# A change to a kernel

A Trainium2 kernel in raw Bass. Each change is traced through the code before it is run; then its result is given, and at the end why.

## The inputs

From the reference program:

~~~python
D_MODEL = 1024
BATCH = 1
SEQ = 512
DEPTH = 2
HEAD_DIM = 64
SB_HEADS = 4
MLA_HEADS = 4
RWKV_HEADS = 8
SB_WIDTH = SB_HEADS * HEAD_DIM
MLA_WIDTH = MLA_HEADS * HEAD_DIM
RWKV_WIDTH = RWKV_HEADS * HEAD_DIM
MIX_WIDTH = SB_WIDTH + MLA_WIDTH + RWKV_WIDTH
MLA_Q_LORA = 192
MLA_KV_LORA = 128
MLA_NOPE_DIM = 64
MLA_ROPE_DIM = 32
MLA_V_DIM = HEAD_DIM
ROPE_THETA = 10000.0
RWKV_DECAY_LORA = 64
RWKV_AAA_LORA = 64
RWKV_GATE_LORA = 128
RWKV_GN_EPS = 64e-5
SB_COLS = 3 * SB_WIDTH
MLA_COLS = MLA_Q_LORA + MLA_KV_LORA + MLA_ROPE_DIM
RWKV_COLS = 3 * RWKV_WIDTH + RWKV_DECAY_LORA + RWKV_AAA_LORA + RWKV_GATE_LORA
IN_COLS = SB_COLS + MLA_COLS + RWKV_COLS
D_FF = 2816
CONV_WIDTH = 3
Q_BLOCK = 128
LN_EPS = 1e-5
RMS_EPS = 1e-6
DEEPNORM_ALPHA = (2 * DEPTH) ** 0.25
DEEPNORM_BETA = (8 * DEPTH) ** -0.25
N_MIXERS = 2
N_LAYERS_A = (DEPTH + N_MIXERS - 1) // N_MIXERS
N_LAYERS_B = DEPTH // N_MIXERS
LRU_WIDTH = D_MODEL
LRU_HEADS = 4
CONV_WIDTH_2 = 4
LRU_C = 8.0
def setup_inputs(seed=0):
    out = dict(first_inputs(seed))
    for name, value in second_inputs(seed + 1).items():
        if name != "x":
            out[name + "_2"] = value
    return out
def setup_inputs(seed=0):
    import zlib
    import numpy as np
    out = dict(_drawn_inputs(seed))
    spreads = {}
    factors = {'mla_q_norm': 8.0,
     'mla_kv_norm': 8.0,
     'rwkv_w2': 8.0,
     'rwkv_a0': 7.211,
     'rwkv_k_k': 5.611,
     'rwkv_k_a': 4.78,
     'rwkv_gn_g': 8.0,
     'rwkv_gn_b': 8.0,
     'ffn_conv_b': 8.0,
     'norm_mix_g_2': 3.414,
     'lru_b_y_2': 8.0,
     'lru_b_in_2': 5.911,
     'lru_conv_b_2': 5.516,
     'lru_b_a_2': 8.0,
     'lru_b_x_2': 8.0,
     'lru_b_out_2': 22.199,
     'norm_ffn_g_2': 3.641,
     'pool_scale_2': 4.137}
    for name, (base, spread) in spreads.items():
        noise = np.random.default_rng([zlib.crc32(name.encode()), seed]).standard_normal(out[name].shape)
        drawn = base * np.exp(spread * noise) if base else spread * noise
        out[name] = __import__('jax').numpy.asarray(drawn.astype(out[name].dtype))
    for name, factor in factors.items():
        out[name] = (out[name] * factor).astype(out[name].dtype)
    return out
~~~

## The kernel

This version passes the check below. Parts that the changes do not touch are left out, as marked.

~~~python
from contextlib import ExitStack, contextmanager
import numpy as np
import concourse.bass as bass
from concourse import mybir
F32 = mybir.dt.float32
F32R = mybir.dt.float32r
I32 = mybir.dt.int32
ALU = mybir.AluOpType
ACT = mybir.ActivationFunctionType
AX_X = mybir.AxisListType.X
P = 128
S = 512
D = 1024
KT = D // P
CHUNK = KT * P
BLOCKS = S // P
DEPTH = 2
HD = 64
# ... lines 19 to 28 left out
C_MLA, C_SB, C_WAG = 0, 3, 9
C_UP, C_LORA = 11, 14
C_KRV = (13,) + tuple(range(15, 26))
C_WO = 26
C_FFN = []
# ... lines 34 to 37 left out
LC = _s
# ... lines 39 to 45 left out
XH2, XL2 = 32, 23
def uses_before(s, parity, special, both=()):
    return sum(1 for c in range(s) if c in both or (c % 2 == parity and c not in special))
BOTH1 = tuple(range(C_WO, C_WO + KT))
USES1 = [uses_before(LC, p, SPECIAL1, BOTH1) for p in range(2)]
class Place:
# ... lines 52 to 59 left out
    def bank(self, s, parity):
# ... lines 61 to 73 left out
    at, out = 0, {}
# ... lines 75 to 79 left out
V2, NV2 = columns(VECS2)
# ... lines 81 to 83 left out
VC, NVC = columns(CONSTS)
def constants():
# ... lines 86 to 102 left out
    inv = 1.0 / (np.float32(10000.0) ** (np.arange(0, 32, 2, dtype=np.float32) / np.float32(32)))
# ... lines 104 to 111 left out
def pool_bands():
# ... lines 113 to 116 left out
        for count in (np.full_like(t, win), np.minimum(t + 1, win)):
            out.append(np.where(inside, np.float32(1) / count.astype(np.float32), 0.0) - (t == s))
# ... lines 119 to 125 stand in the diff
    return k - (k > 7)
class Chain:
# ... lines 128 to 132 left out
        wait = self.apart or type(self.eng).wait_ge
# ... lines 134 to 142 left out
def build(nc, x_in, stream, mod_stream, vecs1, vecs2, consts, bands, c_rows, out):
    ctx = ExitStack()
    with ctx:
# ... lines 146 to 148 left out
        def at(name, shape, offset, dt=F32):
# ... lines 150 to 157 left out
        xh_at = top[0]
        xh = sb("xh", [P, KT, S], F32R)
        xl_at = top[0]
        xl = sb("xl", [P, KT, S], F32R)
# ... lines 162 to 164 left out
        cst = sb("cst", [P, NVC])
# ... lines 166 to 168 left out
        pv2 = sb("pv2", [P, NV2])
        cond = sb("cond", [P, D])
        mod = sb("mod", [P, DEPTH, 48])
        small = sb("small", [P, 16, 8])
# ... lines 173 to 180 left out
        norm_sum = at("norm_sum", [P, S], krv_at)
        norm_sq = at("norm_sq", [P, S], krv_at + 2048)
        sq = at("sq", [P, 2, S], krv_at + 4096)
        nt = at("nt", [P, 2, S], krv_at + 12288)
# ... lines 185 to 250 left out
        inv = at("inv", [P, 32, 32], at0)
# ... lines 252 to 275 left out
        shift_h = rg("shift_h", [P, 8], F32R)
        shift_l = rg("shift_l", [P, 8], F32R)
# ... lines 278 to 285 left out
        aux = [ctx.enter_context(nc.psum_tensor(f"aux{i}", [P, S], F32)) for i in range(6)]
        def sem(name):
            return ctx.enter_context(nc.semaphore(name))
        def const(name, rows=slice(0, P), n=None, off=0):
            n = n if n is not None else dict(CONSTS)[name]
            return cst[rows, VC[name] + off:VC[name] + off + n]
        def vec(name, t, rows=slice(0, P)):
            return pv[rows, bass.ds(V1[name] + t, 1)]
        def vec2(name, t):
            return pv2[:, bass.ds(V2[name] + t, 1)]
# ... lines 296 to 305 left out
        bank_free = [sem("bank0_read"), sem("bank1_read")]
        mod_landed = [sem("mod_landed0"), sem("mod_landed1")]
        mod_done, mod_out = sem("mod_done"), sem("mod_out")
        cond_sig, cond_ready = sem("cond_sig"), sem("cond_ready")
        xh_ready, xl_ready = sem("xh_ready"), sem("xl_ready")
        dve_chain, act_chain, pool_chain = sem("dve_chain"), sem("act_chain"), sem("pool_chain")
        sq_ready, sums_tile, sums_pe = sem("sq_ready"), sem("sums_tile"), sem("sums_pe")
        var_ready, sd_ready, stat_ready, rows_pe = (sem("var_ready"), sem("sd_ready"),
                                                    sem("stat_ready"), sem("rows_pe"))
        mean_ready, mean_pe, centred_x = sem("mean_ready"), sem("mean_pe"), sem("centred_x")
        n_mul, n_aff, xl_pool = sem("n_mul"), sem("n_aff"), sem("xl_pool")
# ... lines 317 to 347 left out
        wo_pe, sq_added = sem("wo_pe"), sem("sq_added")
# ... lines 349 to 354 left out
        lam_a, fold_ready = sem("lam_a"), sem("fold_ready")
        xc_ready, ax_read, a_ready = sem("xc_ready"), sem("ax_read"), sem("a_ready")
# ... lines 357 to 360 left out
        band_landed, shift_hi, shift_ready = (sem("band_landed"), sem("shift_hi"),
                                              sem("shift_ready"))
        zshift_pe, zshift_ready = sem("zshift_pe"), sem("zshift_ready")
        z_pe, z_out, pool_pe, sq_pe = sem("z_pe"), sem("z_out"), sem("pool_pe"), sem("sq_pe")
        out_tile, out_done = sem("out_tile"), sem("out_done")
# ... lines 366 to 375 left out
        LORA_BANKS = (aux[4], aux[5], aux[2], aux[3])
# ... lines 377 to 396 left out
        def wait_apart(eng, sem, value):
            eng.wait_ge(sem, value)
            eng.nop(nofuse=True)
        block = ctx.enter_context(nc.Block())
        @block.sync
        def _(sp):
# ... lines 403 to 421 left out
            first = C_FFN[0][0]
            with sp.Fori(0, DEPTH) as layer:
                n0 = layer * LC + 2
# ... lines 425 to 450 left out
        def _(pe):
# ... lines 452 to 487 left out
            def shared_low(tile_at, pool_at):
                def wait(k):
                    if k in POOL_LOW:
                        pe.wait_ge(xl_pool, pool_at + POOL_LOW.index(k) + 1)
                    else:
                        before = sum(1 for t in POOL_LOW if t < k)
                        pe.wait_ge(xl_ready, tile_at + k - before + 1)
                return wait
            def paired(pl, s, q, tile, order, h=xh, l=xl):
                done = []
                for k in order:
                    tile(k)
                    done.append(k)
                    for j in range(2):
                        if len(done) == 1 and len(order) == KT:
                            pe.wait_ge(lo_done, pl.chunk(s + j) + 1)
                            pe.wait_ge(bank_free[j], pl.use(s + j))
                        m = triple(s + j, k, h, l)
                        if len(done) == len(order):
                            m.then_inc(pe_chunk, 1)
                        elif len(order) == KT and k < 4 and set(range(4)) <= set(done):
                            m.then_inc(pe_half, 1)
                for j in range(2):
                    pe.wait_ge(lo_half, 2 * q + j + 1)
                    pe.wait_ge(bank_free[j], pl.use(s + j, 1))
                    for k in range(KT):
                        if k == 4:
                            pe.wait_ge(lo_done, pl.chunk(s + j, 1) + 1)
                        m = triple(s + j, k, h, l)
                    m.then_inc(pe_chunk, 1)
# ... lines 518 to 522 left out
            def section(pl, s, count, h, l, tiles=KT, tile_sem=None, tile_at=0):
                for j in range(2):
                    dense(pl, s + j, 0, h, l, tiles, tile_sem if j == 0 else None, tile_at)
                if count > 2:
# ... lines 527 to 535 stand in the diff
            def rows(bank, n):
                for t in range(BLOCKS):
                    m = pe.matmul(bank[:, t * P:(t + 1) * P],
                                  stat[:, n, t:t + 1].to_broadcast([P, P]),
                                  const("ident"), start=True, stop=True)
# ... lines 541 to 551 stand in the diff
                for n, _, last in parts:
                    if n == 0:
                        pe.wait_ge(bank_free[1], tail)
                    else:
                        pe.wait_ge(sq_ready, 8 * k + 8)
                    m = add(n, last, False, True)
                m.then_inc(sums_pe, 1)
                if k == 6:
                    return
                if centred:
                    pe.wait_ge(mean_ready, k + 1)
                    rows(aux[5], 0).then_inc(mean_pe, 1)
                pe.wait_ge(stat_ready, k + 1)
                rows(aux[4], 2).then_inc(rows_pe, 1)
# ... lines 566 to 758 left out
            def inverses(L):
                def product(n, b):
# ... lines 761 to 763 left out
                    for p in range(4):
                        for e in range(2):
                            for c in range(2):
                                r, h = HALVES[c], 2 * p + e
                                first = slice(HD * c, HD * c + 32)
# ... lines 769 to 887 left out
            def group_var(L, b):
                pe.wait_ge(u_read1, L * 4 + min(b + 3, 3) + 1)
                pe.wait_ge(ysq_ready, L * 4 + b + 1)
                pe.matmul(aux[1][:], const("heads"), ysq[:, b % 2, :], start=True,
                          stop=True).then_inc(gv_pe, 1)
            for L in range(DEPTH):
                pl = place1(L)
# ... lines 895 to 901 stand in the diff
                value_tokens(L, pl)
                dense(pl, C_WAG + 1, 0, xh, xl)
                latent_up(L, pl)
                dense(pl, C_KRV[0], 0, xh, xl)
# ... lines 906 to 913 left out
                for e in range(2):
                    pe.wait_ge(bank_free[e], pl.bank(C_WO + 2, e))
# ... lines 916 to 930 left out
                norm_sums(L * 2, pl.bank(C_WO + 8, 1))
                for g, tiles in enumerate(GROUPS1):
# ... lines 933 to 939 stand in the diff
                            tile_at=L * 22 + 8 * g)
                norm_sums(L * 2 + 1, pl.use(C_FFN[2][1] + 7) + 1)
            pl = PLACE2
            H0 = DEPTH * 22
            norm_sums(4)
            arriving(pl, C_IN, 4, KT, in_turn(xl_ready, XL2))
# ... lines 946 to 1057 left out
        def _(act):
            chain = Chain(act, act_chain)
            def prepare(pl, s, i=0, lead=False):
                slot = s % 2
                act.wait_ge(w_landed[slot], pl.landed(s, i))
                if not lead:
                    act.wait_ge(pe_chunk, pl.chunk(s, i) - 1)
                act.activation(wh[:, slot].rearrange("p k m -> p (k m)"), raw[:, slot, :],
                               ACT.Copy).then_inc(hi_done, 1)
            def done(pl, s, i=0, more=True):
                if more:
                    prepare(pl, s + 2, i)
                else:
                    act.wait_ge(pe_chunk, pl.chunk(s, i) + 1)
            def early(pl, s, q):
                for j in range(2):
                    act.wait_ge(w_landed[j], pl.landed(s + j, 1))
                    act.wait_ge(pe_half, 2 * q + j + 1)
                    act.activation(wh[:, j, 0:4].rearrange("p k m -> p (k m)"),
                                   raw[:, j, 0:4 * P], ACT.Copy).then_inc(hi_half, 1)
            def rest(pl, s):
                slot = s % 2
                act.wait_ge(pe_chunk, pl.chunk(s) + 1)
                act.activation(wh[:, slot, 4:8].rearrange("p k m -> p (k m)"),
                               raw[:, slot, 4 * P:8 * P], ACT.Copy).then_inc(hi_done, 1)
            def square(k, m):
                if m == 1:
                    act.wait_ge(sums_pe, k)
                elif m and k in (0, 2):
                    act.wait_ge(sq_added, 3 * k + max(1, m - 2))
                else:
                    act.wait_ge(sums_tile, 7 * norms_summed(k) + max(m + 1, 2))
                act.activation(sq[:, m % 2, :], x[:, m, :], ACT.Square).then_inc(sq_ready, 1)
# ... lines 1091 to 1093 left out
            def norm_stats(k):
                act.wait_ge(var_ready, k + 1)
# ... lines 1096 to 1111 stand in the diff
                split_hi(xh[:, m, :], x[:, m, :])
                if m < 2:
                    prepare(place1(0), m, 0, True)
# ... lines 1115 to 1117 left out
            lam = pv2[:, V2["lam"]:V2["lam"] + 8]
            chain(act.activation(small[:, 0, :], lam, ACT.Abs))
            chain(act.activation(small[:, 0, :], small[:, 0, :], ACT.Exp, scale=-1.0))
            act.activation(small[:, 1, :], small[:, 0, :], ACT.Ln, bias=1.0).then_inc(lam_a, 1)
# ... lines 1122 to 1124 left out
            def projections(L, pl):
                act.wait_ge(vecs_ready, L + 1)
                early(pl, C_MLA, L * 2)
                for j in range(2):
                    rest(pl, C_MLA + j)
                    act.activation(cq[:, j, :], dbank[j][:], ACT.Copy).then_inc(bank_free[j], 1)
                done(pl, C_MLA + 2)
                act.activation(ckv[:], dbank[0][:], ACT.Copy).then_inc(bank_free[0], 1)
# ... lines 1133 to 1190 left out
                for n in range(12):
                    p, src = n % 4, LORA_BANKS[n % 4][:]
# ... lines 1193 to 1200 left out
                    else:
                        if p >= 2:
                            act.wait_ge(cum_ready, L * 4 + p - 1)
                        a = act.activation(decay[:, p % 2, :], src, ACT.Sigmoid,
                                           bias=vec("w0", p))
                    a.then_inc(lora_read, 1)
                done(pl, C_LORA)
            def attention(L, pl):
                def weights(u):
# ... lines 1210 to 1218 left out
                    else:
                        act.wait_ge(mx_ready, L * (NU // 2) + u - NU // 2 + 1)
                        act.activation(keep[:, b, 0:n], z[:, 0:n], ACT.Exp, scale=MLA_SCALE,
                                       bias=small[:, 2, b:b + 1],
# ... lines 1223 to 1276 left out
            def prepare_chunks(L):
                base, i = L * 36, 0
                for upper, lower, mid in ((mtU, bl[:, 1], 0), (nT, lkT, 1)):
                    for b in range(BLOCKS):
                        for e in range(2):
                            act.wait_ge(prep_pe, base + i + 1)
                            src = pairs(aux[i % 6][:])
# ... lines 1284 to 1293 left out
            def scan_chunks(L):
                act.wait_ge(inv_turned, L * 2 + 1)
                halves = XT[:].rearrange("q p (n t) -> q (p n) t", t=HD)
                act.activation(halves[:, :, 0:32], xT32[:], ACT.Copy,
                               scale=const("upper_half")).then_inc(xt_ready, 1)
                act.activation(halves[:, :, 32:64], xT32[:], ACT.Copy,
                               scale=const("lower_half")).then_inc(xt_ready, 1)
# ... lines 1301 to 1356 left out
            def hidden_hi(ready, value, slot_i, j):
                act.wait_ge(ready, value)
                act.activation(hidh[:, slot_i, :], hf[:, j, :], ACT.Copy).then_inc(hidh_ready, 1)
            for L in range(DEPTH):
# ... lines 1361 to 1364 left out
                for m in range(4):
                    mix_part(L, m)
# ... lines 1367 to 1377 stand in the diff
                        t = L * 22 + 8 * g + i
                        if g == i == 0:
# ... lines 1380 to 1382 left out
                        else:
                            done(pl, up, i)
# ... lines 1385 to 1396 left out
                        act.activation(gel[:], cv[:], ACT.Gelu, bias=vec("conv_b", 8 * g + i))\
                           .then_inc(gel_ready, 1)
                    hidden_hi(bank_free[1], pl.use(up + 1, tiles - 1) + 1, tiles - 1, 0)
                    for i in range(KT // 2):
                        for j in range(2):
# ... lines 1402 to 1424 stand in the diff
                act.wait_ge(ua_zero, DEPTH + 1)
                act.activation(ua[:, 3:S + 3], dbank[j][:], ACT.Identity,
                               bias=vec2("b_in", m)).then_inc(bank_free[j], 1)
                act.wait_ge(xc_ready, m + 1)
                act.activation(hidh[:, m, :], xc[:, m, :], ACT.Copy).then_inc(hidh_ready, 1)
# ... lines 1430 to 1437 left out
            def gates(h):
                for o in range(4):
# ... lines 1440 to 1444 left out
                    act.activation(to[m], aux[(4 * h + o) % 6][:], ACT.Sigmoid,
                                   bias=vec2(("b_a", "b_x")[o // 2], m)).then_inc(ax_read, 1)
# ... lines 1447 to 1464 left out
            def gelu(m):
                i, j = m // 2, m % 2
                if m < 4:
                    act.wait_ge(bank_free[j], pl.use(C_Y + j, i) + 1)
                    act.activation(gate[:, m, :], gate[:, m, :], ACT.Gelu_apprx_tanh,
                                   bias=vec2("b_y", m)).then_inc(gate_ready, 1)
                else:
                    act.activation(gate[:, m, :], dbank[j][:], ACT.Gelu_apprx_tanh,
                                   bias=vec2("b_y", m)).then_inc(bank_free[j], 1)
# ... lines 1474 to 1504 left out
            gated_hi_2(7)
# ... lines 1506 to 1515 stand in the diff
                    m = i * 2 + j
                    gated_add(C_OUT + j, i, m, j, lambda m: mod[:, 0, bass.ds(16 + m, 1)],
                              lambda m: small[:, 8, bass.ds(m, 1)], 5)
# ... lines 1519 to 1526 stand in the diff
                        act.wait_ge(hf_ready, t)
# ... lines 1528 to 1530 left out
                    if first:
# ... lines 1532 to 1539 left out
                    def down(i, more):
                        for j in range(2):
# ... lines 1542 to 1547 left out
                            if ahead:
                                act.activation(xh[:, m, :], x[:, m, :], ACT.Copy,
                                               scale=small[:, 9, m:m + 1]).then_inc(xh_ready, 1)
# ... lines 1551 to 1562 left out
            def pool_shift(c):
                act.wait_ge(zshift_pe, c + 1)
                act.activation(z_shift[:, 2 * c:2 * c + 2, :].rearrange("p g o -> p (g o)"),
                               aux[5][:], ACT.Copy).then_inc(zshift_ready, 1)
            def pool_square(m):
# ... lines 1568 to 1570 left out
                act.activation(sq[:, m % 2, :], x[:, m, :], ACT.Square).then_inc(sq_ready, 1)
            pool_shift(0)
            norm_stats(6)
            done(pl, C_POOL)
            pool_shift(1)
            done(pl, C_POOL + 1)
            for m in range(KT):
# ... lines 1578 to 1587 stand in the diff
            tt, stt, ts = dve.tensor_tensor, dve.scalar_tensor_tensor, dve.tensor_scalar
            MUL, ADD, SUB = ALU.mult, ALU.add, ALU.subtract
            def prepare(n, slot):
                dve.wait_ge(hi_done, n + 1)
                tt(wl[:, slot].rearrange("p k m -> p (k m)"), raw[:, slot, :],
                   wh[:, slot].rearrange("p k m -> p (k m)").bitcast(F32), SUB)\
                    .then_inc(lo_done, 1)
            def done(pl, s, i=0, more=True):
                n = pl.chunk(s, i)
                if more:
                    prepare(n + 2, s % 2)
                dve.wait_ge(pe_chunk, n + 1)
# ... lines 1600 to 1611 left out
            def refill(pl, s, i=0, more=True):
                if more:
                    prepare(pl.chunk(s, i) + 2, s % 2)
            def low(dst, src, hi, ready):
                tt(dst, src, hi.bitcast(F32), SUB).then_inc(ready, 1)
            def norm_scale(k, centred, eps):
                dve.wait_ge(sums_pe, k + 1)
                mean, ex2, var, inv = stat[:, 0, 0:4], stat[:, 0, 4:8], stat[:, 1, 0:4], \
                    stat[:, 2, 0:4]
                if centred:
                    ts(stat[:, 0, :], aux[4][:, 0:8], 1.0 / D, None, MUL).then_inc(mean_ready, 1)
                    dve.wait_ge(mean_ready, k + 1)
                    chain(stt(var, mean, -1.0, mean, MUL, MUL))
# ... lines 1625 to 1640 stand in the diff
                dve.wait_ge(rows_pe, k + 1)
                def scale(m):
# ... lines 1643 to 1649 stand in the diff
                        centre(k, m + lead)
                    if m + 1 < KT:
# ... lines 1652 to 1668 stand in the diff
                if m < 2:
                    prepare(m, m)
            dve.wait_ge(in_landed, 32)
            dve.wait_ge(cond_sig, 1)
            tt(cond[:], cond[:], sig_c[:], MUL).then_inc(cond_ready, 1)
# ... lines 1674 to 1833 left out
            def diagonals(L):
                view = mtU[:].rearrange("q p (b n t) -> q p b n t", b=BLOCKS, n=2)
                dst = diag[:].rearrange("q t (p b n) -> q p b n t", p=4, b=BLOCKS)
# ... lines 1837 to 1866 left out
            def scan_chunks(L):
                k0 = L * 4
                halves = XT[:].rearrange("q p (b n t) -> q p b n t", b=BLOCKS, n=2)
                for b in range(BLOCKS):
                    dve.wait_ge(q_pe, k0 + b + 1)
                    dve.wait_ge(xt_ready, L * 2 + 2)
                    dst = halves[:, :, b, :, 32:64]
# ... lines 1874 to 1910 left out
                for b in range(BLOCKS):
# ... lines 1912 to 1916 left out
                    for c in range(2):
                        dve.wait_ge(gz_pe, k * 2 + c + 1)
                        src = pairs(aux[2 + c][:])
# ... lines 1920 to 1948 left out
            def residual(pl, s, i, m, alpha):
                dve.wait_ge(pe_chunk, pl.chunk(s, i) + 1)
                if alpha:
                    stt(x[:, m, :], x[:, m, :], ALPHA, dbank[s % 2][:], MUL, ADD)\
                        .then_inc(bank_free[s % 2], 1)
# ... lines 1954 to 1959 stand in the diff
                attention(L, pl)
                diagonals(L)
                inverses(L)
                for a in range(2):
                    refill(pl, C_WO + a)
                scan_chunks(L)
                for a in range(2, 4):
                    refill(pl, C_WO + a)
                for a in range(4):
                    for e in range(2):
                        if e == 0:
                            dve.wait_ge(wo_pe, L * 8 + 4 + a + 1)
                        else:
# ... lines 1973 to 1979 stand in the diff
                            if m > 2:
# ... lines 1981 to 1988 stand in the diff
                        if g == 2:
                            return
                        m = g * MODS + off + 2 * i + j
                        dve.wait_ge(mod_landed[j], (L * MODS + m // 2 + 1) * 16)
                        dve.tensor_tensor_reduce(mraw[:, j, :], mraw[:, j, :], cond[:], 1.0, 0.0,
                                                 MUL, ADD, mod_col[:, m:m + 1])\
# ... lines 1995 to 1998 left out
                    for i in range(tiles):
# ... lines 2000 to 2020 left out
                        tt(hf[:, 0, :], gel[:], dbank[1][:], MUL).then_inc(bank_free[1], 1)
                        mod_product(0, i, 1)
                    hidden_lo(tiles - 1)
                    for i in range(4):
                        for j in range(2):
                            residual(pl, down + j, i, i * 2 + j, g == 0)
                            refill(pl, down + j, i)
                            mod_product(16, i, j)
# ... lines 2029 to 2054 stand in the diff
                dve.wait_ge(bank_free[j], pl.use(C_IN + j, i) + 1)
                chain(ts(xc[:, m, :], ua[:, 3:S + 3], vec2("conv3", m), vec2("conv_b", m),
                         MUL, ADD))
                chain(stt(xc[:, m, :], ua[:, 2:S + 2], vec2("conv2", m), xc[:, m, :], MUL, ADD))
                chain(stt(xc[:, m, :], ua[:, 1:S + 1], vec2("conv1", m), xc[:, m, :], MUL, ADD))
                stt(xc[:, m, :], ua[:, 0:S], vec2("conv0", m), xc[:, m, :], MUL, ADD)\
                    .then_inc(xc_ready, 1)
# ... lines 2062 to 2129 left out
            for i in range(4):
                for j in range(2):
# ... lines 2132 to 2135 left out
                    tt(x[:, m, :], x[:, m, :], nt[:, j, :], ADD).then_inc(y_add, 1)
                    if i:
# ... lines 2138 to 2144 stand in the diff
                        dve.wait_ge(bank_free[j], pg.use(c0 + j, i) + 1)
                        tt(hf[:, j, :], gel[:], gel[:], MUL).then_inc(hf_ready, 1)
                        dve.wait_ge(hidh_ready, t + hidh0 + 1)
                        low(hidl[:, i * 2 + j, :], hf[:, j, :], hidh[:, i * 2 + j, :],
                            hidl_ready)
                    if first:
# ... lines 2151 to 2158 left out
                    def down(i, more):
                        for j in range(2):
                            m = i * 2 + j
                            dve.wait_ge(pe_chunk, pg.chunk(c0 + 8 + j, i) + 1)
                            stt(x[:, m, :], dbank[j][:], mod[:, lay, bass.ds(40 + m, 1)],
                                x[:, m, :], MUL, ADD).then_inc(bank_free[j], 1)
# ... lines 2165 to 2194 left out
            def token_scale(g):
                dve.wait_ge(zshift_ready, g // 2 + 1)
                for b in range(BLOCKS):
# ... lines 2198 to 2203 left out
                    stt(z_tok[:, g, b, :], ZBANKS[g][b // 2][:, 256 * (b % 2):256 * (b % 2) + 256],
                        stat[:, 2, b:b + 1], z_shift[:, g, :], MUL, ADD).then_inc(z_out, 1)
# ... lines 2206 to 2209 left out
            dve.wait_ge(stat_ready, 7)
# ... lines 2211 to 2215 left out
            refill(pl, C_POOL + 1)
            for m in range(KT):
                pool_add(m)
            ffn2(C_F1, 7, 7, 1, 24, 32, H0 + 16, True)
# ... lines 2220 to 2228 stand in the diff
            for n, s in enumerate((mod_done, mod_done, sums_tile, sums_tile)):
                pool.memset(small[:, 14, n:n + 1], 0.0).then_inc(s, 1)
            pool.wait_ge(in_landed, 32)
            def clear_sums(k, ready, value, centred=False):
                pool.wait_ge(sums_pe, k)
                wait_apart(pool, ready, value)
                if k in (0, 2):
                    chain(pool.memset(norm_sum[:], 0.0))
                    return
# ... lines 2238 to 2246 stand in the diff
                for m in range(KT - 1):
                    pool.wait_ge(sq_ready, 8 * s + m + 1)
                    pool.wait_ge(sums_tile, 7 * norms_summed(s) + m + 2)
                    if s in (0, 2):
                        pool.tensor_tensor(norm_sum[:], norm_sum[:], x[:, m, :], ALU.add)\
                            .then_inc(sums_tile, 1)
                        continue
                    if centred:
                        pool.tensor_tensor(norm_sum[:], norm_sum[:], x[:, m, :], ALU.add)
                    pool.tensor_tensor(norm_sq[:], norm_sq[:], sq[:, m % 2, :], ALU.add)\
                        .then_inc(sums_tile, 1)
# ... lines 2258 to 2263 stand in the diff
                pool.tensor_scalar(one_minus[:, 14:18], pv[:, V1["k_a"]:V1["k_a"] + 4], -1.0, 1.0,
                                   ALU.mult, ALU.add).then_inc(vecs_ready, 1)
# ... lines 2266 to 2306 left out
                def masked(t, b, name, ready):
                    v = t[:, :, block_at(b)].rearrange("q p (n t) -> q p n t", n=2)
                    pool.tensor_tensor(v, v, mask(name), ALU.mult).then_inc(ready, 1)
# ... lines 2310 to 2314 left out
                    masked(bl[:, 1], b, "tri_incl", lb_masked)
                    masked(lkT, b, "tri_incl", lk_masked)
# ... lines 2317 to 2329 stand in the diff
                    for m in (2 * h, 2 * h + 1):
                        pool.tensor_tensor(gx[m], gx[m], xc[:, m, :], ALU.mult)\
                            .then_inc(gx_ready, 1)
            pool.wait_ge(n_aff, 32)
# ... lines 2334 to 2340 stand in the diff
    r = np.zeros((n, a.shape[1]), np.float32)
    part = a[k0:k0 + n]
    r[:part.shape[0]] = part
    return r
# ... lines 2345 to 2415 left out
    at = 0
# ... lines 2417 to 2464 left out
~~~

## The check

Each version is built for the chip and then run in the instruction-level simulator with its race detector on. The run must end, and the outputs must be finite and agree with the reference within bounds. A version can fail by a data race, a semaphore race, a deadlock, NaN or inf, wrong values, a read of memory that it has not written, or a refusal by the build. The simulator fills memory that was never written with NaN and refuses most reads of bytes that still belong to an earlier tile.

## Change 1, to the kernel above

~~~diff
--- before.py
+++ after.py
@@ -119,7 +119,6 @@
     return np.stack(out, 1).astype(np.float32)
 LN_EXP = "natural_log_exp_and_others"
 POOL_LOW = (1, 3, 5)
-LN_ORDER = (0, 2, 1, 4, 3, 6, 5, 7)
 def norms_scaled(k):
     return k - (k > 6)
 def norms_summed(k):
@@ -527,9 +526,9 @@
                     with pe.Fori(1, count // 2) as i:
                         for j in range(2):
                             dense(pl, s + j, i, h, l, tiles)
-            def add(n, src, first, last):
+            def add(n, src, first, last, bank=aux[4]):
                 for t in range(BLOCKS):
-                    m = pe.matmul(aux[4][:, 4 * n + t:4 * n + t + 1],
+                    m = pe.matmul(bank[:, 4 * n + t:4 * n + t + 1],
                                   src[:, t * P:(t + 1) * P], const("ones", n=1),
                                   start=first and t == 0, stop=last, skip_group_check=True)
                 return m
@@ -541,11 +540,37 @@
                 return m
             def norm_sums(k, tail=None, spare=2):
                 centred = tail is not None
+                if k == 4:
+                    for m in range(KT):
+                        pe.wait_ge(sq_ready, 8 * k + m + 1)
+                        add(1, sq[:, m % 2, :], m == 0, m == KT - 1, aux[3])\
+                            .then_inc(sums_tile if m < KT - 1 else sums_pe, 1)
+                    pe.wait_ge(n_mul, 8 * k)
+                    pe.wait_ge(stat_ready, k + 1)
+                    rows(aux[4], 2).then_inc(rows_pe, 1)
+                    for _ in range(spare):
+                        pe.matmul(aux[0][:], const("ident"), cst[:, 0:S], start=True, stop=True)
+                    return
+                if k in (0, 2):
+                    pe.wait_ge(n_mul, 8 * k)
+                    pe.wait_ge(bank_free[1], tail)
+                    add(0, x[:, KT - 1, :], True, False)
+                    pe.wait_ge(sums_tile, 7 * k + 9)
+                    add(0, norm_sum[:], False, True)
+                    pe.wait_ge(sq_added, 3 * k + 6)
+                    add(1, norm_sq[:], False, False)
+                    pe.wait_ge(sq_ready, 8 * k + 8)
+                    add(1, sq[:, 1, :], False, True).then_inc(sums_pe, 1)
+                    pe.wait_ge(mean_ready, k + 1)
+                    rows(aux[5], 0).then_inc(mean_pe, 1)
+                    pe.wait_ge(stat_ready, k + 1)
+                    rows(aux[4], 2).then_inc(rows_pe, 1)
+                    for _ in range(spare):
+                        pe.matmul(aux[0][:], const("ident"), cst[:, 0:S], start=True, stop=True)
+                    return
                 parts = ((0, norm_sum[:], x[:, KT - 1, :]),
                          (1, norm_sq[:], sq[:, 1, :]))[0 if centred else 1:]
                 pe.wait_ge(sums_tile, 7 * norms_summed(k) + 9)
-                if k in (0, 2):
-                    pe.wait_ge(sq_added, 3 * k + 6)
                 pe.wait_ge(n_mul, 8 * norms_scaled(k))
                 for n, most, _ in parts:
                     add(n, most, n == parts[0][0], False)
@@ -895,7 +920,7 @@
                 if L == 0:
                     paired(pl, C_MLA, L * 2, in_turn(xl_ready, 0), range(KT))
                 else:
-                    paired(pl, C_MLA, L * 2, shared_low(13, 3), LN_ORDER)
+                    paired(pl, C_MLA, L * 2, shared_low(13, 3), range(KT))
                 latent_sums(L)
                 for s in range(C_SB + 1, C_WAG + 1):
                     dense(pl, s, 0, xh, xl)
@@ -933,7 +958,7 @@
                     up, down = C_FFN[g]
                     if g == 0:
                         arriving(pl, up, L * 2 + 1, 2 * tiles,
-                                 shared_low(8 + L * 10, L * 6), LN_ORDER)
+                                 shared_low(8 + L * 10, L * 6), range(KT))
                     else:
                         section(pl, up, 2 * tiles, xh, xl)
                     section(pl, down, KT, hidh, hidl, tiles, tile_sem=hidl_ready,
@@ -1096,16 +1121,17 @@
                 act.activation(stat[:, 2, 0:4], stat[:, 2, 0:4], ACT.Sqrt).then_inc(sd_ready, 1)
             def split_hi(dst, src):
                 act.activation(dst, src, ACT.Copy).then_inc(xh_ready, 1)
-            def layer_norm(k, g, b, then=None):
+            def layer_norm(k, b, then=None):
                 norm_stats(k)
                 for m in range(KT):
                     act.wait_ge(n_mul, 8 * k + m + 1)
+                    if then is None:
+                        act.activation(xh[:, m, :], nt[:, m % 2, :], ACT.Identity,
+                                       bias=vec(b, m)).then_inc(xh_ready, 1)
                     act.activation(x[:, m, :], nt[:, m % 2, :], ACT.Identity,
-                                   scale=vec(g, m), bias=vec(b, m)).then_inc(n_aff, 1)
-                    act.wait_ge(n_aff, 8 * k + m + 1)
-                    if then is None:
-                        split_hi(xh[:, m, :], x[:, m, :])
-                    else:
+                                   bias=vec(b, m)).then_inc(n_aff, 1)
+                    if then is not None:
+                        act.wait_ge(n_aff, 8 * k + m + 1)
                         square(then, m)
             for m in range(KT):
                 act.wait_ge(x_landed[m // 2], 16)
@@ -1367,11 +1393,12 @@
                 scan_chunks(L)
                 for a in range(4):
                     for e in range(2):
-                        if e:
+                        if e and a < 3:
                             done(pl, C_WO + 4 + a)
                         act.wait_ge(bank_free[e], pl.bank(C_WO + 5 + a, e))
                         square(L * 2, 2 * a + e)
-                layer_norm(L * 2, "ln1_g", "ln1_b")
+                done(pl, C_WO + 7)
+                layer_norm(L * 2, "ln1_b")
                 for g, tiles in enumerate(GROUPS1):
                     up, down = C_FFN[g]
                     for i in range(tiles):
@@ -1402,23 +1429,21 @@
                             done(pl, down + j, i)
                             if g == 2:
                                 squares(pl, L * 2 + 1, down + j, i * 2 + j, i)
-                layer_norm(L * 2 + 1, "ln2_g", "ln2_b", 4 if L == DEPTH - 1 else None)
+                if L == DEPTH - 1:
+                    act.wait_ge(mod_out, DEPTH)
+                    act.activation(shift_h[:], mod[:, 1, 0:8], ACT.Copy).then_inc(shift_hi, 1)
+                layer_norm(L * 2 + 1, "ln2_b", 4 if L == DEPTH - 1 else None)
             pl = PLACE2
             H0 = DEPTH * 22
-            act.wait_ge(n_aff, 32)
-            act.wait_ge(mod_out, DEPTH)
-            act.activation(shift_h[:], mod[:, 1, 0:8], ACT.Copy).then_inc(shift_hi, 1)
-            def modulated(k, scale, bias):
-                act.wait_ge(fold_ready, 1)
+            def modulated(k, bias):
                 norm_stats(k)
                 n0 = 8 * norms_scaled(k)
                 for m in range(KT):
                     act.wait_ge(n_mul, n0 + m + 1)
-                    act.activation(nt[:, m % 2, :], nt[:, m % 2, :], ACT.Identity,
-                                   scale=scale(m), bias=bias(m)).then_inc(n_aff, 1)
-                    act.wait_ge(n_aff, n0 + m + 1)
-                    split_hi(xh[:, m, :], nt[:, m % 2, :])
-            modulated(4, lambda m: small[:, 4, m:m + 1], lambda m: mod[:, 0, m:m + 1])
+                    act.activation(xh[:, m, :], nt[:, m % 2, :], ACT.Identity,
+                                   bias=bias(m)).then_inc(xh_ready, 1)
+            act.wait_ge(fold_ready, 1)
+            modulated(4, lambda m: mod[:, 0, m:m + 1])
             def conv_input(i, j):
                 m = i * 2 + j
                 act.wait_ge(xc_ready, m)
@@ -1506,10 +1531,14 @@
             def gated_add(s, i, m, j, scale, bias, k):
                 if i == 0:
                     rest(pl, s)
+                elif i < 3:
+                    done(pl, s, i)
                 else:
-                    done(pl, s, i)
+                    done(pl, s, i, False)
                 act.activation(nt[:, j, :], dbank[j][:], ACT.Identity, scale=scale(m),
                                bias=bias(m)).then_inc(bank_free[j], 1)
+                if i == 3:
+                    prepare(pl, s + 2, i)
             early(pl, C_OUT, 5)
             for i in range(4):
                 for j in range(2):
@@ -1519,8 +1548,7 @@
                     act.wait_ge(y_add, m + 1)
                     square(5, m)
             def ffn2(c0, q, k, lay, hid0, last):
-                modulated(k, lambda m: small[:, 5 if lay == 0 else 10, m:m + 1],
-                          lambda m: mod[:, lay, 24 + m:25 + m])
+                modulated(k, lambda m: mod[:, lay, 24 + m:25 + m])
                 def group(pg, h0, first, stats, end):
                     def up(i, j):
                         t = h0 + i * 2 + j
@@ -1578,10 +1606,6 @@
                 pool_square(m)
             ffn2(C_F1, 7, 7, 1, 32, True)
             norm_stats(8)
-            for m in range(KT):
-                act.wait_ge(n_mul, 8 * norms_scaled(8) + m + 1)
-                act.activation(x[:, m, :], nt[:, m % 2, :], ACT.Copy,
-                               scale=vec2("final_g", m)).then_inc(out_tile, 1)
         @block.vector
         def _(dve):
             chain = Chain(dve, dve_chain)
@@ -1625,16 +1649,20 @@
                     chain(tt(var, var, ex2, ADD))
                     ts(inv, var, 0.0, eps, ALU.max, ADD).then_inc(var_ready, 1)
                 else:
-                    ts(inv, aux[4][:, 4:8], 1.0 / D, eps, MUL, ADD).then_inc(var_ready, 1)
+                    ts(inv, aux[3 if k == 4 else 4][:, 4:8], 1.0 / D, eps, MUL, ADD)\
+                        .then_inc(var_ready, 1)
                 dve.wait_ge(sd_ready, k + 1)
                 dve.reciprocal(inv, inv).then_inc(stat_ready, 1)
             def centre(k, m):
                 if m == 0:
                     dve.wait_ge(mean_pe, k + 1)
                 tt(x[:, m, :], x[:, m, :], aux[5][:], SUB).then_inc(centred_x, 1)
-            def normal(m):
-                tt(nt[:, m % 2, :], x[:, m, :], aux[4][:], MUL).then_inc(n_mul, 1)
-            def centred_tiles(k, xh_at):
+            def normal(m, gain):
+                stt(nt[:, m % 2, :], x[:, m, :], gain, aux[4][:], MUL, MUL).then_inc(n_mul, 1)
+            def shifted_low(m, shift):
+                stt(xl[:, m, :], nt[:, m % 2, :], shift, xh[:, m, :].bitcast(F32), ADD, SUB)\
+                    .then_inc(xl_ready, 1)
+            def centred_tiles(k, g, b, xh_at, xl_at):
                 lead = 3
                 for m in range(lead):
                     centre(k, m)
@@ -1643,7 +1671,10 @@
                     dve.wait_ge(centred_x, 8 * k + m + 1)
                     if m >= 2:
                         dve.wait_ge(n_aff, 8 * k + m - 1)
-                    normal(m)
+                        if xh_at is not None:
+                            dve.wait_ge(xl_ready, xl_at + m - 1
+                                        - sum(1 for t in POOL_LOW if t < m - 1))
+                    normal(m, vec(g, m))
                 scale(0)
                 for m in range(KT):
                     if m + lead < KT:
@@ -1652,17 +1683,17 @@
                         scale(m + 1)
                     if xh_at is not None and m not in POOL_LOW:
                         dve.wait_ge(xh_ready, xh_at + m + 1)
-                        low(xl[:, m, :], x[:, m, :], xh[:, m, :], xl_ready)
-            def norm_tiles(k, xh_at, xl_at):
+                        shifted_low(m, vec(b, m))
+            def norm_tiles(k, gain, shift, xh_at, xl_at):
                 dve.wait_ge(rows_pe, norms_scaled(k) + 1)
-                normal(0)
+                normal(0, gain(0))
                 for m in range(KT):
                     if m + 1 < KT:
                         if m:
                             dve.wait_ge(xl_ready, xl_at + m)
-                        normal(m + 1)
+                        normal(m + 1, gain(m + 1))
                     dve.wait_ge(xh_ready, xh_at + m + 1)
-                    low(xl[:, m, :], nt[:, m % 2, :], xh[:, m, :], xl_ready)
+                    shifted_low(m, shift(m))
             for m in range(KT):
                 dve.wait_ge(xh_ready, m + 1)
                 low(xl[:, m, :], x[:, m, :], xh[:, m, :], xl_ready)
@@ -1954,6 +1985,21 @@
                 else:
                     tt(x[:, m, :], x[:, m, :], dbank[s % 2][:], ADD)\
                         .then_inc(bank_free[s % 2], 1)
+            def folds():
+                dve.wait_ge(mod_out, DEPTH)
+                def fold(dst, l, at, gain):
+                    return stt(small[:, dst, :], mod[:, l, at:at + 8], 1.0, gain, ADD, MUL)
+                def gain(name, l):
+                    return pv2[:, V2[name] + 8 * l:V2[name] + 8 * l + 8]
+                fold(4, 0, 8, gain("mix_g", 0))
+                fold(5, 0, 32, gain("ffn_g", 0))
+                fold(9, 1, 8, gain("mix_g", 1))
+                fold(10, 1, 32, gain("ffn_g", 1))
+                dve.wait_ge(shift_hi, 1)
+                tt(shift_l[:], mod[:, 1, 0:8], shift_h[:].bitcast(F32), SUB).then_inc(shift_ready, 1)
+                tt(small[:, 8, :], mod[:, 0, 16:24], gain("b_out", 0), MUL)
+                tt(small[:, 11, :], mod[:, 1, 16:24], gain("pool_scale", 0), MUL)\
+                    .then_inc(fold_ready, 1)
             for L in range(DEPTH):
                 pl = place1(L)
                 projections(L, pl)
@@ -1973,7 +2019,7 @@
                             dve.wait_ge(pe_chunk, pl.chunk(C_WO + 4 + a) + 1)
                         m = 2 * a + e
                         tt(x[:, m, :], x[:, m, :], dbank[e][:], ADD).then_inc(bank_free[e], 1)
-                        if e:
+                        if e and a < 3:
                             refill(pl, C_WO + 4 + a)
                         if m >= 2:
                             dve.wait_ge(sq_ready, 16 * L + m)
@@ -1981,8 +2027,9 @@
                                 dve.wait_ge(sq_added, 6 * L + m - 2)
                             tt(norm_sq[:], sq[:, 0, :] if m == 2 else norm_sq[:],
                                sq[:, (m - 1) % 2, :], ADD).then_inc(sq_added, 1)
+                refill(pl, C_WO + 7)
                 norm_scale(L * 2, True, LN_EPS)
-                centred_tiles(L * 2, L * 16 + 8)
+                centred_tiles(L * 2, "ln1_g", "ln1_b", L * 16 + 8, L * 10 + 8)
                 for g, tiles in enumerate(GROUPS1):
                     up, down = C_FFN[g]
                     def mod_product(off, i, j):
@@ -2029,26 +2076,14 @@
                 dve.wait_ge(mod_done, (L + 1) * 2 * MODS + 2)
                 tt(mod[:, bass.ds(L, 1), :].rearrange("p l c -> p (l c)"), mod_col[:],
                    pv2[:, bass.ds(V2["b_mod"] + L * 48, 48)], ADD).then_inc(mod_out, 1)
+                if L == DEPTH - 1:
+                    folds()
                 norm_scale(L * 2 + 1, True, LN_EPS)
-                centred_tiles(L * 2 + 1, 16 if L == 0 else None)
+                centred_tiles(L * 2 + 1, "ln2_g", "ln2_b", 16 if L == 0 else None, 13)
             pl = PLACE2
             H0 = DEPTH * 22
-            dve.wait_ge(mod_out, DEPTH)
-            def fold(dst, l, at, gain):
-                return stt(small[:, dst, :], mod[:, l, at:at + 8], 1.0, gain, ADD, MUL)
-            def gain(name, l):
-                return pv2[:, V2[name] + 8 * l:V2[name] + 8 * l + 8]
-            fold(4, 0, 8, gain("mix_g", 0))
-            fold(5, 0, 32, gain("ffn_g", 0))
-            fold(9, 1, 8, gain("mix_g", 1))
-            fold(10, 1, 32, gain("ffn_g", 1))
-            dve.wait_ge(shift_hi, 1)
-            tt(shift_l[:], mod[:, 1, 0:8], shift_h[:].bitcast(F32), SUB).then_inc(shift_ready, 1)
-            tt(small[:, 8, :], mod[:, 0, 16:24], gain("b_out", 0), MUL)
-            tt(small[:, 11, :], mod[:, 1, 16:24], gain("pool_scale", 0), MUL)\
-                .then_inc(fold_ready, 1)
             norm_scale(4, False, RMS_EPS)
-            norm_tiles(4, XH2, XL2)
+            norm_tiles(4, lambda m: small[:, 4, m:m + 1], lambda m: mod[:, 0, m:m + 1], XH2, XL2)
             early(4)
             def conv(i, j):
                 m = i * 2 + j
@@ -2138,7 +2173,8 @@
                         refill(pl, C_OUT + j, i)
             def ffn2(c0, q, k, lay, tiles_at, hid0, hidh0, last):
                 norm_scale(k, False, RMS_EPS)
-                norm_tiles(k, XH2 + tiles_at, XL2 + tiles_at)
+                norm_tiles(k, lambda m: small[:, 5 if lay == 0 else 10, m:m + 1],
+                           lambda m: mod[:, lay, 24 + m:25 + m], XH2 + tiles_at, XL2 + tiles_at)
                 def group(pg, h0, first, end, ahead=False):
                     def up(i, j):
                         t = h0 + i * 2 + j
@@ -2220,9 +2256,8 @@
             norm_scale(8, False, RMS_EPS)
             dve.wait_ge(rows_pe, norms_scaled(8) + 1)
             for m in range(KT):
-                if m >= 2:
-                    dve.wait_ge(out_tile, m - 1)
-                normal(m)
+                stt(x[:, m, :], x[:, m, :], vec2("final_g", m), aux[4][:], MUL, MUL)\
+                    .then_inc(out_tile, 1)
         @block.gpsimd
         def _(pool):
             chain = Chain(pool, pool_chain, wait_apart)
@@ -2238,9 +2273,9 @@
                 if centred:
                     pool.memset(norm_sum[:], 0.0)
                 chain(pool.memset(norm_sq[:], 0.0))
-            def low_parts(xh_at):
+            def low_parts(x_at):
                 for m in POOL_LOW:
-                    pool.wait_ge(xh_ready, xh_at + m + 1)
+                    pool.wait_ge(n_aff, x_at + m + 1)
                     pool.tensor_tensor(xl[:, m, :], x[:, m, :], xh[:, m, :].bitcast(F32),
                                        ALU.subtract).then_inc(xl_pool, 1)
             def sum_tiles(s, centred=False):
@@ -2258,6 +2293,8 @@
             for L in range(DEPTH):
                 pool.wait_ge(vecs_landed, 16 * (L + 1))
                 wait_apart(pool, n_aff, L * 16)
+                if L:
+                    wait_apart(pool, xl_ready, L * 10 + 8)
                 chain(pool.tensor_copy(pv[:], pv_next[:]))
                 pool.tensor_scalar(one_minus[:, 0:14], pv[:, V1["mu"]:V1["mu"] + 14], -1.0, 1.0,
                                    ALU.mult, ALU.add)
@@ -2317,13 +2354,11 @@
                 clear_sums(L * 2, mixl_ready, L * 8 + 8, True)
                 pool.memset(ua[:, 0:3], 0.0).then_inc(ua_zero, 1)
                 sum_tiles(L * 2, True)
-                low_parts(L * 16 + 8)
+                low_parts(L * 16)
                 clear_sums(L * 2 + 1, n_aff, L * 16 + 8, True)
                 sum_tiles(L * 2 + 1, True)
                 if L == 0:
-                    low_parts(16)
-            clear_sums(4, sums_pe, 4)
-            sum_tiles(4)
+                    low_parts(8)
             def gated_inputs():
                 for h in range(4):
                     pool.wait_ge(ax_read, 4 * h + 4)
@@ -2334,7 +2369,7 @@
             pool.memset(ua[:, 0:3], 0.0).then_inc(ua_zero, 1)
             pool.wait_ge(xc_ready, 8)
             gated_inputs()
-            for k, ready, value in ((5, xc_ready, 8), (6, n_aff, 48), (8, n_aff, 56)):
+            for k, ready, value in ((5, xc_ready, 8), (6, xl_ready, XL2 + 16), (8, xl_ready, XL2 + 32)):
                 clear_sums(k, ready, value)
                 sum_tiles(k)
 def rows(a, k0, n=P):
~~~

### Trace

1. The hunks in the diff's order.
 - `LN_ORDER` goes; `add` gains `bank`.
 - `norm_sums` gets separate paths for k=4 (`aux[3]`, `sums_tile` from PE) and k in (0,2).
 - Two calls take `range(KT)`.
 - `layer_norm` writes `xh` and `x` straight from `nt`.
 - `done(pl, C_WO + 7)` and `refill(pl, C_WO + 7)` move after their loops.
 - `shift_h` and the folds move before norm 3.
 - `modulated` writes `xh` only and drops its `n_aff` increments.
 - `gated_add` at i=3 prepares after its evacuation.
 - The final gain moves to DVE, in place in `x`.
 - `normal` takes the gain; `shifted_low` replaces `low`.
 - Pool: `low_parts` waits `n_aff`, the `pv` copy waits `xl_ready`, norm 4 is dropped, and clears 6 and 8 wait `xl_ready`.

2. Norm 4 on PE. `sums_tile` starts at 2, and four norms of 7 bring it to 30.
 - ACT `square(4,0)` waits 28+2=30. `square(4,1)` waits `sums_pe` 4. `square(4,2)` waits 31, which PE's m=0 add gives after reading `sq[:,0]`. `square(4,7)` waits 36, PE's m=5, the last reader of slot 1.
 - PE ends at 37 and raises `sums_pe` to 5, the value `norm_scale(4)` needs.
 - Pool resumes `sums_tile` only after `clear_sums(5)` waits `sums_pe` 5, so the two incrementers never overlap.
 - PE reaches this code after its norm 3 rows, so ACT's waits inside `layer_norm(3)` do not close a cycle.

3. Does `aux[3]` hold sound sums? The m=0, t=0 matmul has `start`, clearing the bank's bits. As the Trainium skill says of PSUM, later matmuls without the flag overwrite where the bit is clear and add where it is set. So columns 4 to 7 are overwritten once, then accumulated for m=1..7. DVE reads just `[:,4:8]` after `sums_pe` 5. Meanwhile `normal` reads `aux[4]` and `centre` reads `aux[5]`, different banks. `rows(aux[4], 2)` waits `n_mul` 32, so DVE's norm 3 reads are over.

4. Norms 0 and 2. The first matmul, `add(0, x[:, KT - 1, :], True, False)`, waits `bank_free[1]` at `tail`, when DVE has added tile 7. Columns 0 to 3 then take `norm_sum` after `sums_tile` 7k+9 (9 and 23). Columns 4 to 7 start without the flag on cleared bits, take `norm_sq` after `sq_added` 3k+6 (6 and 12; DVE gives six per norm), and take `sq[:,1]` after `sq_ready` 8k+8. Every source is complete before its read.

5. `layer_norm` and the `nt` slots. Could `normal(m)` overwrite a slot still being read?
 - ACT's two reads of tile m-2 precede `n_aff` 8k+m-1; ScalarE is strict FIFO.
 - DVE's own read is covered by the new `xl_ready` wait. For norm 0, `xl_at`=8: m=2 waits 9 (tile 0); m=3 waits 9 (tile 1 belongs to Pool, which does not read `nt`); m=4 waits 10; m=6 waits 11; m=7 waits 11.
 - Five increments per norm give 8→13→18→23, matching 8, 13, 18 and `XL2`=23. In norm 3 there are no lows and `xh_at` is None, so the wait is skipped.
 - `shifted_low(0)` is issued before `scale(2)`, so no self-deadlock arises. It waits `xh_ready`, which follows `n_mul`, ordering the read of `nt`.

6. `xh_ready` goes 8, 16, 24, 32, matching `xh_at` 8, 16, 24 and `XH2`=32. Pool's `low_parts` bases 0, 8 and 16 match `n_aff` before norms 0, 1 and 2. `n_aff` is on the `x` activation issued after the `xh` one, so both operands have landed. `xl_pool` advances 3 per call: 0, 3, 6, as the PE calls expect. With `range(KT)` PE waits tile 1 from Pool early, but Pool's work there waits on ACT alone.

7. `paired` with the ascending order: `pe_half` fires at k=3 when `{0,1,2,3}` is done, once per j; tiles 4 to 7 fail `k < 4`. Counts hold.

8. `pv` now has DVE readers in the norms. `normal` finishes before `n_aff` 16, but the last `shifted_low` of norm 1 does not. The added `wait_apart(pool, xl_ready, L * 10 + 8)` is 18 at L=1, exactly that read's increment. That hazard is met by the new line.

9. Moved `done`/`refill` for `C_WO + 7`. ACT's `square(7)` needs `bank_free[1]` from DVE's tile 7 and `sq_added` 5 from tile 6, neither of which depends on the deferred prepare. DVE then waits `hi_done`, which ACT gives after `square(7)`; both precede the norm statistics. The order of `hi_done` increments is unchanged.

10. Folds. DVE raises `mod_out` to 2, waits it, folds, then waits `shift_hi`. ACT waits `mod_out` 2 and writes `shift_h` before `norm_stats(3)`, so no cycle. `small[:,4]` reaches DVE's `normal` through `fold_ready`, ACT's wait, and then `sd_ready` 5. Rows 5 and 10 come later still. The address of `shift_h` comes from omitted lines, so an overlap with norm 3 buffers cannot be tested.

11. Lost `n_aff` counts. Pool's 48 and 56 would hang, but they became `XL2 + 16` and `XL2 + 32`. Norms 4 and 5 give 16; `tiles_at`=24 shows eight more before norm 7, which ends at 32. Remaining printed waits ask at most 32, which norm 3 supplies. Omitted SP lines are not visible.

12. `norm_tiles`: `normal(m+1)` waits `xl_at + m`, so `shifted_low(m-1)` is done; that one waited `xh_ready` for the same tile, so ACT has left the slot too. At norm 4's `normal(0)`, ACT's reads of tiles 6 and 7 precede `sq_ready` 40 and hence `rows_pe` 5.

13. Operands: `normal` has `x` and a `[P,1]` gain in SBUF and one PSUM tensor, within the limit of one PSUM tensor input to VectorE. `shifted_low` computes (nt+shift)-xh, the wanted low part.

14. `gated_add` at i=3 waits `pe_chunk`, evacuates, then prepares the same chunk; DVE's add needs only the evacuation. The final loop writes `x` after `sums_pe` 9, when all squares are read, and `out_tile` still counts eight.

15. No printed line gives a fault. The riskiest access is `shifted_low` reading `nt` beside the next `normal`, closed by `dve.wait_ge(xl_ready, xl_at + m - 1 ...)`. Residual doubt lies in the placement of `shift_h` and in omitted waits. The forecast is a pass.

Verdict before the run: it passes the check (chance of passing: 77 in 100).

### Result

The version passed the check. It also gave the right result on a Trainium2 chip.

## Why change 1 passed

A near version failed with a data race:

~~~text
RaceCondition: Single-core race (core 0)
WRITE(pv_57) without proper synchronization with prior op READ(pv_57) which is DVE instruction #732, but this WRITE is only synchronized with DVE instructions through #731.
[cut]
~~~

From that version to this one:

~~~diff
--- before.py
+++ after.py
@@ -2294,4 +2294,6 @@
                 pool.wait_ge(vecs_landed, 16 * (L + 1))
                 wait_apart(pool, n_aff, L * 16)
+                if L:
+                    wait_apart(pool, xl_ready, L * 10 + 8)
                 chain(pool.tensor_copy(pv[:], pv_next[:]))
                 pool.tensor_scalar(one_minus[:, 0:14], pv[:, V1["mu"]:V1["mu"] + 14], -1.0, 1.0,
~~~

The place where the near version broke is the reload of `pv`. In the passing kernel DVE's low part was `low(xl[:, m, :], x[:, m, :], xh[:, m, :], xl_ready)`, which read no `pv`. ACT read the norm's bias, and Pool's `wait_apart(pool, n_aff, L * 16)` covered that read. Now DVE runs `shifted_low(m, vec(b, m))`, so DVE reads `pv` late.

At L=1 Pool waits for `n_aff` 16. ACT's increment for tile 7 follows `n_mul` 16, which is `normal(7)`. Program order on DVE then gives `shifted_low(6)` and `shifted_low(7)`, and `n_aff` 16 follows neither. `pool.tensor_copy(pv[:], pv_next[:])` could overwrite the bias they read.

The added `wait_apart(pool, xl_ready, L * 10 + 8)` asks for 18. The first eight low parts give 8, and norms 0 and 1 add five each, so 18 is tile 7's increment.

Without that line the near version's message reports a write of `pv_57` unsynchronized with the read at DVE #732, ordered only through #731. Likely #731 is `normal(7)` and #732 `shifted_low(6)`; the message names no tile. The deciding rule comes from the message: an overwrite must be ordered after every earlier read, and a wait covers only what precedes its increment.

The trace in hindsight. Step 8 decided it: it named `pv`, the late read by `shifted_low`, and the count 18. It named only the last `shifted_low` of norm 1; the one for tile 6 also follows `normal(7)` and is equally outside `n_aff` 16. Step 15 ranked the `nt` slots as riskiest, while the near run shows the `pv` reload failing; no run removes the `nt` wait (not run). Steps 10 and 11 left the placement of `shift_h` and the omitted waits open. The simulator pass settles these for the checker, and the separate chip run gave the right result.

To carry over. When a fused operation makes another engine read a parameter buffer that is reloaded per layer, recount the reload's wait: it must follow that engine's last read, not just the former reader's.
